# A change to a kernel

A Trainium2 kernel in Tile. Each change is traced through the code before it is run; then its result is given, and at the end why.

## The inputs

From the reference program:

~~~python
D_MODEL = 2048
BATCH = 1
SEQ = 256
DEPTH = 2
GRID_W = 64
CTX_LEN = 256
HEAD_DIM = 128
A_HEADS = D_MODEL // (2 * HEAD_DIM)
A_HALF = HEAD_DIM // 2
B_HEADS = D_MODEL // (2 * HEAD_DIM)
B_KV_HEADS = 2
B_GROUP = B_HEADS // B_KV_HEADS
WINDOW = 128
BLOCK = 128
ROPE_BASE = 10000.0
D_MIX = (A_HEADS + B_HEADS) * HEAD_DIM
Q_COLS = (A_HEADS + B_HEADS) * HEAD_DIM
KV_COLS = 2 * A_HEADS * HEAD_DIM + 2 * B_KV_HEADS * HEAD_DIM
KV_SPLITS = [A_HEADS * HEAD_DIM, 2 * A_HEADS * HEAD_DIM, 2 * A_HEADS * HEAD_DIM + B_KV_HEADS * HEAD_DIM]
IN_ATTN = Q_COLS + KV_COLS
HY_ORDER = 2
HY_EMB = 33
HY_FILTER_W = 64
HY_SHORT = 3
HY_DECAY_TARGET = 1e-2
HY_MAX_DECAY_PCT = 0.3
HY_MIN_DECAY_PCT = 1.5
D_FF = 5632
FFN_CONV = 3
EPS = 1e-6
NEG = -1e30
kernel_name = 'hybrid_diffattn_swa_hyena_dit'
~~~

The reference program's inputs, by name, type and shape:

~~~text
x: float32 [1, 256, 2048]
c: float32 [1, 2048]
ctx: float32 [1, 256, 2048]
c_ctx: float32 [2048]
ada_w: float32 [2, 2048, 12288]
ada_b: float32 [2, 12288]
norm1_g: float32 [2, 2048]
norm2_g: float32 [2, 2048]
attn_w_in: float32 [1, 2048, 4608]
attn_w_out: float32 [1, 2048, 2048]
a_q_g: float32 [1, 64]
a_k_g: float32 [1, 64]
a_lam_q1: float32 [1, 64]
a_lam_k1: float32 [1, 64]
a_lam_q2: float32 [1, 64]
a_lam_k2: float32 [1, 64]
a_sub_g: float32 [1, 128]
b_q_g: float32 [1, 128]
b_k_g: float32 [1, 128]
b_sink: float32 [1, 8]
hy_w_in: float32 [1, 2048, 6144]
hy_b_in: float32 [1, 6144]
hy_sconv_w: float32 [1, 3, 6144]
hy_sconv_b: float32 [1, 6144]
hy_f_w0: float32 [1, 33, 64]
hy_f_b0: float32 [1, 64]
hy_f_w1: float32 [1, 64, 64]
hy_f_b1: float32 [1, 64]
hy_f_w2: float32 [1, 64, 64]
hy_f_b2: float32 [1, 64]
hy_f_freq: float32 [1, 64]
hy_f_w3: float32 [1, 64, 8192]
hy_d: float32 [1, 2, 2048]
hy_w_out: float32 [1, 2048, 2048]
ffn_w_gate: float32 [2, 2048, 5632]
ffn_w_val: float32 [2, 2048, 5632]
ffn_conv_w: float32 [2, 3, 5632]
ffn_conv_b: float32 [2, 5632]
ffn_w_down: float32 [2, 5632, 2048]
~~~

## The kernel

This version passes the check below. Parts that the changes do not touch are left out, as marked.

~~~python
import math
from collections import deque
from contextlib import ExitStack
import numpy as np
import concourse.bass as bass
import concourse.tile as tile
from concourse import mybir
from concourse.masks import make_identity
from concourse._compat import with_exitstack
F32 = mybir.dt.float32
F32R = mybir.dt.float32r
I32 = mybir.dt.int32
# ... lines 13 to 15 left out
P = 128
D = 2048
T = 256
KT = D // P
NF = 5632
NFT = NF // P
NCH = NF // 512
# ... lines 23 to 28 left out
COLS = {}
def _col_layout():
    off = 0
    for name, n in (
        ("s", 2 * KT), ("ada_b", 2 * 96), ("n1", 2 * KT), ("n2", 2 * KT), ("hb", 48), ("hsw", 3 * 48),
        ("hsb", 48), ("hd", 2 * KT), ("cw", 2 * 3 * NFT), ("cb", 2 * NFT), ("subg", 1),
# ... lines 35 to 55 left out
def host_layout(i):
# ... lines 57 to 59 left out
    parts = {
# ... lines 61 to 64 left out
        "subg": a["a_sub_g"][0][:, None],
# ... lines 66 to 74 left out
    out = {
# ... lines 76 to 78 left out
        "ada_w": a["ada_w"], "w_in": a["attn_w_in"][0], "w_out": a["attn_w_out"][0],
        "hw_in": a["hy_w_in"][0], "hw_out": a["hy_w_out"][0],
        "wg": a["ffn_w_gate"], "wv": a["ffn_w_val"], "wd": a["ffn_w_down"],
# ... lines 82 to 129 left out
    deltas = np.linspace(mind, maxd, D, dtype=f32)
    decay = np.exp((-tl * np.abs(deltas)).astype(f32).astype(np.float64)).astype(f32)
    return {
        "k_tab": tab, "k_fg": fg, "k_z": np.ascontiguousarray(z.T),
        "k_decay": np.ascontiguousarray(decay.reshape(2, P, D).transpose(1, 0, 2)),
    }
TAB = {"ca": 0, "sa": 128, "cb": 256, "sb": 512, "mask": 768, "wf": 1024}
MAGIC = 12582912.0
C1 = 6.28125
_r2 = 2.0 * math.pi - C1
# ... lines 140 to 153 stand in the diff
    uid = [0]
    def nm(s):
        uid[0] += 1
        return f"{s}{uid[0]}"
    def q4(shape, dt=F32, name="q"):
        return pool.tile(shape, dt, tag="q4", bufs=NQ4, name=nm(name))
    def s2(shape, dt=F32, name="s"):
        return pool.tile(shape, dt, tag="s2", bufs=NS2, name=nm(name))
    def s1(shape, dt=F32, name="u"):
# ... lines 163 to 170 stand in the diff
        if name in dbg:
            for g, t in enumerate(tiles):
                SP.dma_start(dbg[name][:, 4 * g:4 * g + 4], t.bitcast(F32) if t.dtype != F32 else t)
    cst = keep([P, NCOLS], "cst")
    rw = q4([P, NROWS - 8], F32, "rw")
    sink = keep([P, 8], "sink")
    ident = keep([P, P], "ident")
    ones = keep([P, P], "ones")
    adaV = keep([P, 2, 6, KT], "adaV")
    cada = keep([P, 2, KT], "cada")
    invn = keep([P, 2, KT], "invn")
    SP.dma_start(cst, cols)
    def col(name, i=0, n=1):
        o, _ = COLS[name]
# ... lines 185 to 190 left out
    class Bg:
        def __init__(self):
            self.q = deque()
            self.credit = 0.0
        def add(self, gen, name=None):
            self.q.append((gen, name))
        def step(self, rate):
            self.credit += rate
            while self.credit >= 1.0 and self.q:
                self.credit -= 1.0
                self.one()
            if not self.q:
                self.credit = 0.0
        def one(self):
            try:
                next(self.q[0][0])
            except StopIteration:
                self.q.popleft()
        def drain(self, name=None):
            while self.q and (name is None or any(n == name for _, n in self.q)):
                self.one()
    ada_bg, bg = Bg(), Bg()
# ... lines 213 to 219 stand in the diff
            bg.step(rate)
    def wload(src):
        raw = pool.tile([P, 2, 512], F32, tag="raw", bufs=NRAW, name=nm("raw"))
        SP.dma_start(raw, src.rearrange("(k p) c -> p k c", p=P))
        return raw
    def wsplit(raw):
        hi = pool.tile([P, 2, 512], F32R, tag="whi", bufs=NW, name=nm("whi"))
        lo = pool.tile([P, 2, 512], F32R, tag="wlo", bufs=NW, name=nm("wlo"))
        A.copy(hi, raw)
        V.tensor_tensor(lo, raw, hi, op=ALU.subtract)
        return hi, lo
    def mm3(o, lh, ll, rh, rl, first, last, **kw):
        PE.matmul(o, lh, rh, start=first, stop=False, **kw)
        PE.matmul(o, lh, rl, start=False, stop=False, **kw)
        PE.matmul(o, ll, rh, start=False, stop=last, **kw)
    def split(hi, lo, src):
        A.copy(hi, src)
        V.tensor_tensor(lo, src, hi, op=ALU.subtract)
    def newton(y, v, n):
        t = tiny([P, n])
        V.tensor_scalar(t.bitcast(I32), v.bitcast(I32), 1, None, op0=ALU.logical_shift_right)
        V.tensor_scalar(y.bitcast(I32), t.bitcast(I32), -1, 0x5F3759DF, op0=ALU.mult, op1=ALU.add)
        for _ in range(3):
# ... lines 243 to 250 stand in the diff
                PE.matmul(pss[:, tt: tt + 1], a[:, tt * P:(tt + 1) * P], ones[:, 0:1], start=i == 0, stop=i == n - 1)
        v = tiny([P, 2])
# ... lines 253 to 259 stand in the diff
            PE.matmul(pb[:, tt * P:(tt + 1) * P], ones, dg[:, tt * P:(tt + 1) * P], start=True, stop=True)
        return pb
    def square_into(acc, x, first):
        if first:
            A.activation(acc, x, AF.Square)
        else:
            sq = s2([P, T])
            A.activation(sq, x, AF.Square)
            V.tensor_tensor(acc, acc, sq, op=ALU.add)
    class Normed:
        def __init__(self, xg, pb, gain, sh):
            self.a = (xg, pb, gain, sh)
            self.done = {}
        def get(self, g):
            if g not in self.done:
                xg, pb, gain, sh = self.a
                hi = q4([P, 4, T], F32R, "hhi")
                lo = q4([P, 4, T], F32R, "hlo")
                t = q4([P, 4, T], F32, "ht") if pb is not None else xg[g]
                for k in range(4):
# ... lines 280 to 287 stand in the diff
        def all(self):
            return [self.get(g) for g in range(4)]
    sl = keep([P, KT, 32], "sl")
    V.memset(sl, 0.0)
    sg = keep([P, 2 * KT], "sg")
    cs2 = col("s", 0, 2 * KT)
    A.activation(sg, cs2, AF.Exp, scale=-1.0)
    V.tensor_scalar(sg, sg, 1.0, None, op0=ALU.add)
    V.reciprocal(sg, sg)
    V.tensor_tensor(sl[:, :, 0:2], sg.rearrange("p (k s) -> p k s", s=2), cs2.rearrange("p (k s) -> p k s", s=2), op=ALU.mult)
    def ada_raw(l, j, kt, h):
        raw = pool.tile([P, 1024], F32, tag="raw", bufs=NRAW, name=nm("araw"))
        SP.dma_start(raw, ada_w[l, kt * P:(kt + 1) * P, j * D + h * 1024:j * D + (h + 1) * 1024])
        return raw
    def ada_gen(l, j):
        acc = [None, None]
        for h in range(2):
            a = pool.tile([P, 1024], F32, tag="aacc", bufs=2, name=nm("aacc"))
            for kt in range(KT):
                raw = ada_raw(l, j, kt, h)
                if kt == 0:
                    V.tensor_scalar(a, raw, sl[:, kt, 0:1], None, op0=ALU.mult)
                else:
                    V.scalar_tensor_tensor(out=a, in0=raw, scalar=sl[:, kt, 0:1], in1=a, op0=ALU.mult, op1=ALU.add)
                yield
            finals.append((l, j, h, a))
            if fin_tag[0]:
# ... lines 315 to 323 stand in the diff
        finals.clear()
    def add_ada(l, j):
        ada_bg.add(ada_gen(l, j), (l, j))
    def gain_of(g, sc, name):
        a = keep([P, KT], name)
        V.scalar_tensor_tensor(out=a, in0=sc, scalar=1.0, in1=g, op0=ALU.add, op1=ALU.mult)
        return a
    spec = [[dram.tile([P, 4, 512], F32, name=f"spec{o}{dc}") for dc in range(4)] for o in range(2)]
    snyq = [[dram.tile([1, 512], F32, name=f"snyq{o}{dc}") for dc in range(4)] for o in range(2)]
    def split_const(off, n, name):
        hi = q4([P, n], F32R, name + "h")
        lo = q4([P, n], F32R, name + "l")
        for h in range(n // 512):
            t = s2([P, 512], F32, "fgt")
            c = slice(512 * h, 512 * h + 512)
# ... lines 339 to 345 stand in the diff
        SP.dma_start(wf, k_tab[:, TAB["wf"]:TAB["wf"] + 8])
        nyt = tiny([P, 8])
        SP.dma_start(nyt, k_fg[:, 2048:2056])
        nyr = keep([P, 4], "nyr", F32R)
        A.copy(nyr, nyt[:, 0:4])
        zt = s2([HEMB, T])
        SP.dma_start(zt, k_z)
        w0 = s1([HEMB, HW])
        SP.dma_start(w0, f_w0)
        w12 = s2([HW, 4 * HW])
        SP.dma_start(w12[:, 0:2 * HW], f_w12)
        A.copy(w12[:, 2 * HW:3 * HW], w12[:, HW:2 * HW])
        yield
# ... lines 359 to 365 stand in the diff
            k = s2([m, T])
            V.tensor_scalar(k, u, 1.0 / (2.0 * math.pi), MAGIC, op0=ALU.mult, op1=ALU.add)
            V.tensor_scalar(k, k, MAGIC, None, op0=ALU.subtract)
            for c in (C1, C2, C3):
                V.scalar_tensor_tensor(out=u, in0=k, scalar=-c, in1=u, op0=ALU.mult, op1=ALU.add)
            V.tensor_scalar(u, u, PI_F, -PI_F, op0=ALU.min, op1=ALU.max)
            a = s2([m, T]) if i < 2 else keep([P, T], "fa")
            A.activation(a, u, AF.Sin)
            yield
# ... lines 375 to 379 left out
        for dc in range(4):
            w3 = pool.tile([P, 2, 512], F32, tag="raw", bufs=NRAW, name=nm("w3"))
            for d in range(2):
                SP.dma_start(w3[d * HW:(d + 1) * HW], w3v[:, :, d, dc * 512:(dc + 1) * 512])
            dec = pool.tile([P, 2, 512], F32, tag="raw", bufs=NRAW, name=nm("dec"))
            SP.dma_start(dec, k_decay[:, :, dc * 512:(dc + 1) * 512])
            for o in range(2):
                hl = [q4([P, 2, 512], F32R, "fhl") for _ in range(4)]
                nn = []
# ... lines 389 to 395 stand in the diff
                        split(hl[2 * i][:, tt], hl[2 * i + 1][:, tt], h)
                        A.activation(h, h, AF.Abs)
                        ab.append(h)
# ... lines 399 to 405 stand in the diff
                V.reciprocal(invn[:, o, dc * 4:dc * 4 + 4], pn[:, 0:4])
                for half in range(2):
# ... lines 408 to 421 stand in the diff
                ny = s2([1, 512])
                A.activation(ny, p[0:1], AF.Copy, scale=wf[0:1, 4:5])
                SP.dma_start(snyq[o][dc], ny)
                yield
    def load_x(src, name):
        g = []
        for i in range(4):
            t = q4([P, 4, T], F32, name)
            SP.dma_start(t, src[:, 4 * i:4 * i + 4])
            g.append(t)
        return g
    def stream_norm(src, res):
        xg = load_x(src, "x0")
        res.extend(xg)
        yield
        acc = None
        for g in range(4):
            sq = q4([P, 4, T], F32, "sq0")
            A.activation(sq, xg[g], AF.Square)
            if acc is None:
                acc = sq
# ... lines 443 to 449 stand in the diff
            yield
    bg.add(filters(), "filters")
    norm_bg = Bg()
# ... lines 453 to 460 stand in the diff
                PE.matmul(pv[32 * q:32 * q + 32], sl[:, kt], raws[q // 2][:, (q % 2) * 512:(q % 2 + 1) * 512],
                          start=kt == 0, stop=kt == KT - 1, tile_position=(0, 32 * q))
            if j == 1 and kt == 0:
                SP.dma_start(rw, rows[:, 0:NROWS - 8].broadcast_to([P, NROWS - 8]))
                SP.dma_start(sink, rows[:, NROWS - 8:NROWS].broadcast_to([P, 8]))
            bg.step(START_RATE)
# ... lines 467 to 473 stand in the diff
            V.tensor_tensor(dst.rearrange("p (q b) -> p q b", b=4), pt.rearrange("p (b q x) -> p q b x", b=4, q=4)[:, :, :, s],
                            col("ada_b", j * KT, KT).rearrange("p (q b) -> p q b", b=4), op=ALU.add)
    norm_bg.drain()
    if "adaV" in dbg:
        SP.dma_start(dbg["adaV"], adaV[:, 0, 0:2])
    for j in (2, 3, 4):
        add_ada(0, j)
    tabA = q4([P, 1024], F32, "tabA")
    tabB = q4([P, 1024], F32, "tabB")
# ... lines 483 to 485 left out
    subg = keep([P, 1], "subg")
    def tA(i, tt):
        return tabA[:, (i * 2 + tt) * 64:(i * 2 + tt) * 64 + 64]
    def tB(i, tt):
        return tabB[:, (i * 2 + tt) * P:(i * 2 + tt) * P + P]
    def attn_tables():
        raw = q4([P, 1024], F32, "tabs")
        SP.dma_start(raw, k_tab[:, 0:1024])
        ga, gb = row("ga"), row("gb")
        for i in range(4):
            for tt in range(2):
                o = (TAB["sa"] if i % 2 else TAB["ca"]) + tt * 64
                V.scalar_tensor_tensor(out=tA(i, tt), in0=raw[:, o:o + 64], scalar=0.125 if i < 2 else 1.0,
                                       in1=ga[:, i * 64:(i + 1) * 64], op0=ALU.mult, op1=ALU.mult)
                o = (TAB["sb"] if i % 2 else TAB["cb"]) + tt * P
                V.scalar_tensor_tensor(out=tB(i, tt), in0=raw[:, o:o + P], scalar=P ** -0.5 if i < 2 else 1.0,
# ... lines 502 to 508 left out
        V.tensor_reduce(e, pr, axis=AX.X, op=ALU.add)
        A.activation(e, e, AF.Exp)
        V.tensor_tensor(nlam, e[:, 1:2], e[:, 0:1], op=ALU.subtract)
        V.tensor_scalar(nlam, nlam, -LAM_INIT, None, op0=ALU.add)
        V.tensor_scalar(subg, col("subg"), 1.0 - LAM_INIT, None, op0=ALU.mult)
    g0 = gain_of(col("n1", 0, KT), adaV[:, 0, 1], "g0")
    gc0 = gain_of(col("n1", 0, KT), cada[:, 1], "gc0")
    hN = Normed(xg, None, g0, adaV[:, 0, 0])
    cN = Normed(cg, None, gc0, cada[:, 0])
    ga, gb = row("ga"), row("gb")
    def rms_rope(src, nh, n, gain, cg_, sg_):
        w = nh * n
        sq = s2([P, 512], F32, "sq")
        A.activation(sq[:, :w], src, AF.Square)
        ss = tiny([P, nh])
        V.tensor_reduce(ss, sq[:, :w].rearrange("p (h n) -> p h n", n=n), axis=AX.X, op=ALU.add)
        V.tensor_scalar(ss, ss, 1.0 / n, EPS, op0=ALU.mult, op1=ALU.add)
        rs = tiny([P, nh])
        newton(rs, ss, nh)
        xr = s2([P, 512], F32, "xr")
        x3 = xr[:, :w].rearrange("p (h n) -> p h n", n=n)
        V.tensor_tensor(x3, src.rearrange("p (h n) -> p h n", n=n), rs.unsqueeze(2).broadcast_to([P, nh, n]), op=ALU.mult)
        o = s2([P, 512], F32, "ro")
        o3 = o[:, :w].rearrange("p (h n) -> p h n", n=n)
        if cg_ is None:
            V.tensor_tensor(o3, x3, gain.unsqueeze(1).broadcast_to([P, nh, n]), op=ALU.mult)
            return o
        V.tensor_tensor(o3, x3, cg_.unsqueeze(1).broadcast_to([P, nh, n]), op=ALU.mult)
        nf = n // 4
        t5 = sq[:, :w].rearrange("p (h a b f) -> p h a b f", a=2, b=2, f=nf)
        x5 = xr[:, :w].rearrange("p (h a b f) -> p h a b f", a=2, b=2, f=nf)
        s4 = sg_.rearrange("p (a b f) -> p a b f", a=2, b=2)
        for b in range(2):
            for a_ in range(2):
                V.tensor_tensor(t5[:, :, a_, b], x5[:, :, a_, 1 - b],
                                s4[:, a_, b].unsqueeze(1).broadcast_to([P, nh, nf]), op=ALU.mult)
        V.tensor_tensor(o[:, :w], o[:, :w], sq[:, :w], op=ALU.add)
        return o
    def in_proj(c0, banks, with_ctx):
        for hf in range(8):
            wh, wl = wsplit(wload(w_in[hf * 256:(hf + 1) * 256, c0:c0 + 512]))
            for k2 in range(2):
                kt = hf * 2 + k2
                for b in range(len(banks)):
                    sh, sl_ = (hN if b < 2 else cN).get(kt // 4)
                    t = slice((b % 2) * P, (b % 2 + 1) * P)
                    mm3(banks[b], sh[:, kt % 4, t], sl_[:, kt % 4, t], wh[:, k2], wl[:, k2], kt == 0, kt == KT - 1)
            yield
    KTa = [q4([P, 2, 512], F32, "KTa") for _ in range(4)]
# ... lines 558 to 569 stand in the diff
            ko = kt * P
# ... lines 571 to 577 stand in the diff
                A.copy(Va[kt][:, grp * 512:(grp + 1) * 512], banks[b])
            else:
# ... lines 580 to 590 stand in the diff
            nm_ = tiny([P, 2])
# ... lines 592 to 598 stand in the diff
                s = ss_[m]
                V.tensor_reduce(nm_[:, m:m + 1], s, axis=AX.X, op=ALU.max, negate=True)
                p_ = s2([P, 512], F32, "pa")
                A.activation(p_, s, AF.Exp, bias=nm_[:, m:m + 1], accum_out=su[:, m:m + 1])
                pr.append(p_)
            V.reciprocal(r, su)
            cc = tiny([P, 1])
            V.scalar_tensor_tensor(out=cc, in0=su[:, 0:1], scalar=nlam, in1=r[:, 1:2], op0=ALU.mult, op1=ALU.mult)
            V.scalar_tensor_tensor(out=pr[0], in0=pr[1], scalar=cc, in1=pr[0], op0=ALU.mult, op1=ALU.add)
# ... lines 608 to 614 stand in the diff
            mx = tiny([P, 1])
            V.tensor_reduce(mx, s, axis=AX.X, op=ALU.max)
            nm_ = tiny([P, 1])
            sk = sink[:, hb:hb + 1]
            V.tensor_scalar(nm_, mx, sk, -1.0, op0=ALU.max, op1=ALU.mult)
            su = tiny([P, 2])
            pw = s2([P, 512], F32, "pb")
            A.activation(pw, s, AF.Exp, bias=nm_, accum_out=su[:, 0:1])
            A.activation(su[:, 1:2], sk, AF.Exp, bias=nm_)
            r = tiny([P, 1])
# ... lines 625 to 635 stand in the diff
        on = s1([P, P], F32, "on")
        A.activation(on, o[:, 0:P], AF.Copy, scale=r[:, 0:1])
        if is_a:
            sq = s1([P, P], F32, "osq")
            ss = tiny([P, 1])
            A.activation(sq, on, AF.Square, accum_out=ss)
            V.tensor_scalar(ss, ss, 1.0 / P, EPS, op0=ALU.mult, op1=ALU.add)
            rs = tiny([P, 1])
# ... lines 644 to 662 stand in the diff
                    fly.remove(g)
                else:
                    yield
# ... lines 666 to 704 stand in the diff
        def evac(half, banks, ct):
            g = half * 8 + ct
            xt = xs[g // 4][:, g % 4]
            V.scalar_tensor_tensor(out=xt, in0=banks[ct // 2][:, (ct % 2) * T:(ct % 2 + 1) * T], scalar=gate[:, g:g + 1], in1=xt, op0=ALU.mult, op1=ALU.add)
            square_into(acc, xt, g == 0)
        def mm(banks, ct, wh, wl, k2, xh, xl, k, first, last):
            c = ct % 4
# ... lines 712 to 720 stand in the diff
                if i < n - 1:
                    for sub in range(2):
                        for j in range(2):
                            wh, wl = wsplit(wload(src(sub, j)))
                            for k2 in range(2):
                                k = sub * 2 + k2
                                for c in range(4):
                                    ct = j * 4 + c
                                    mm(banks, ct, wh, wl, k2, xh, xl, k, i == 0 and k == 0 and ct % 2 == 0, False)
                            yield
                else:
                    for j in range(2):
                        ws = [wsplit(wload(src(sub, j))) for sub in range(2)]
                        for c in range(4):
                            ct = j * 4 + c
                            for k in range(4):
                                mm(banks, ct, *ws[k // 2], k % 2, xh, xl, k, n == 1 and k == 0 and ct % 2 == 0, k == 3)
                            if c % 2:
                                evac(half, banks, ct - 1)
                                evac(half, banks, ct)
                                yield
    def ffn(l, hN, xs, accs):
        prod = [None] * NCH
        def evac(ch, banks):
            for c in range(4):
                ft = ch * 4 + c
                g, v = banks[c][:, 0:T], banks[c][:, T:2 * T]
                cw = lambda k: col("cw", (l * 3 + k) * NFT + ft)
                t = s2([P, T], F32, "fg")
                A.activation(t, g, AF.Identity, bias=col("cb", l * NFT + ft), scale=cw(1))
                V.scalar_tensor_tensor(out=t[:, 1:], in0=g[:, :T - 1], scalar=cw(0), in1=t[:, 1:], op0=ALU.mult, op1=ALU.add)
                V.scalar_tensor_tensor(out=t[:, :T - 1], in0=g[:, 1:], scalar=cw(2), in1=t[:, :T - 1], op0=ALU.mult, op1=ALU.add)
                A.activation(t, t, AF.Gelu_apprx_tanh)
# ... lines 754 to 763 stand in the diff
                rr = slice(hf * 256, (hf + 1) * 256)
                for i, w in enumerate((wg, wv)):
                    wh, wl = wsplit(wload(w[l, rr, cc]))
                    for k2 in range(2):
                        kt = hf * 2 + k2
                        for c in range(4):
                            mm3(banks[c][:, i * T:(i + 1) * T], wh[:, k2, c * P:(c + 1) * P], wl[:, k2, c * P:(c + 1) * P],
                                hh[:, kt % 4], hl[:, kt % 4], kt == 0 and i == 0, kt == KT - 1, skip_group_check=True)
                    yield
            bg.drain()
            prod[ch] = q4([P, 4, T], F32, "prod")
            bg.add(evac(ch, banks))
        def xsplit(kg):
            if kg == NCH - 1:
                bg.drain()
            hi = q4([P, 4, T], F32R, "ph")
# ... lines 780 to 796 stand in the diff
    hN = Normed(xs, rstd_of(accs), g2, adaV[:, 0, 3])
    for l, j in ((0, 5), (1, 0), (1, 1), (1, 2), (1, 3)):
        add_ada(l, j)
    accs = []
# ... lines 801 to 807 stand in the diff
    xsp = dram.tile([P, KT, T], F32, name="xsp")
    for g in range(4):
        SP.dma_start(xsp[:, 4 * g:4 * g + 4], xs[g])
    add_ada(1, 4)
    fh, fl = (t.rearrange("p (t f) -> p t f", t=2) for t in split_const(0, 1024, "f"))
    gt = q4([P, 2, 2, T], F32R, "g")
    gh, gl = gt[:, 0], gt[:, 1]
    t_ = s2([P, 512], F32, "fgt")
    SP.dma_start(t_, k_fg[:, 1536:2048])
    split(gh.rearrange("p f t -> p (f t)"), gl.rearrange("p f t -> p (f t)"), t_)
    def inv_mat(i, f):
# ... lines 819 to 825 stand in the diff
            hh, hl = hN.get(hf // 2)
            for k2 in range(2):
                kt = hf * 2 + k2
                for c in range(4):
                    mm3(banks[c // 2][:, (c % 2) * T:(c % 2 + 1) * T], wh[:, k2, c * P:(c + 1) * P], wl[:, k2, c * P:(c + 1) * P],
                        hh[:, kt % 4], hl[:, kt % 4], kt == 0 and c % 2 == 0, kt == KT - 1, skip_group_check=True)
            yield
        z = q4([P, 4, T], F32, f"z{part}")
        zs[dc, part] = z
        for c in range(4):
            ct = part * KT + dc * 4 + c
            u = s2([P, T], F32, "hu")
            A.activation(u, banks[c // 2][:, (c % 2) * T:(c % 2 + 1) * T], AF.Identity, bias=col("hb", ct))
# ... lines 839 to 841 left out
            V.scalar_tensor_tensor(out=z[:, c, :T - 1], in0=u[:, 1:], scalar=sw(2), in1=z[:, c, :T - 1], op0=ALU.mult, op1=ALU.add)
    def hy_conv(dc, o, u, gate):
        sA = q4([P, 2, 512], F32, "spA")
        sB = q4([P, 2, 512], F32, "spB")
        sN = s2([P, 512], F32, "spN")
        SP.dma_start(sA, spec[o][dc][:, 0:2])
        SP.dma_start(sB, spec[o][dc][:, 2:4])
        SP.dma_start(sN[1:P], spec[o][dc][1:P, 0])
        SP.dma_start(sN[0:1], snyq[o][dc])
# ... lines 851 to 864 stand in the diff
                    mm3(p, fh[:, tt, c], fl[:, tt, c], vh[:, tt], vl[:, tt], tt == 0, tt == 1)
                yield
            fr, fi = sA[:, f], sB[:, f]
            frs = sN if f == 0 else fr
            yh = q4([P, 2, 512], F32R, "yh")
            yl = q4([P, 2, 512], F32R, "yl")
            for i in range(2):
                m1 = s2([P, 512], F32, "m1")
                m2 = s2([P, 512], F32, "m2")
                V.tensor_tensor(m1, pc, fi if i else fr, op=ALU.mult)
                V.tensor_tensor(m2, pn, frs if i else fi, op=ALU.mult)
                V.tensor_tensor(m1, m1, m2, op=ALU.add if i else ALU.subtract)
                split(yh[:, i], yl[:, i], m1)
# ... lines 878 to 884 stand in the diff
                for f in range(2):
                    for i in range(2):
                        mm3(pp, ys[f][0][:, i, c * P:(c + 1) * P], ys[f][1][:, i, c * P:(c + 1) * P], *inv_mat(i, f), n == 0, n == 3)
                        n += 1
            for c in (2 * cp, 2 * cp + 1):
                ct = dc * 4 + c
                pp = p[:, (c % 2) * T:(c % 2 + 1) * T]
                t = s2([P, T], F32, "gt")
                A.activation(t, u[:, c], AF.Copy, scale=col("hd", o * KT + ct))
                V.scalar_tensor_tensor(out=t, in0=pp, scalar=invn[:, o, ct:ct + 1], in1=t, op0=ALU.mult, op1=ALU.add)
                V.tensor_tensor(gate[:, c], t, gate[:, c], op=ALU.mult)
            yield
    def convs(dc):
        yield from hy_conv(dc, 0, zs[dc, 0], zs[dc, 1])
        yield from hy_conv(dc, 1, zs[dc, 1], zs[dc, 2])
    for dc in range(4):
        for part in range(3):
            drive(hy_proj(dc, part), 1.2, 0.45)
        bg.drain()
        if dc == 0 and "zv" in dbg:
            SP.dma_start(dbg["zv"], zs[0, 0])
        bg.add(convs(dc))
    h2s = {}
    def h2split(kg):
        if kg == 3:
            bg.drain()
        if kg not in h2s:
            hi = q4([P, 4, T], F32R, "h2h")
            lo = q4([P, 4, T], F32R, "h2l")
            split(hi, lo, zs[kg, 2])
            h2s[kg] = (hi, lo)
        return h2s[kg]
    xs = []
    for g in range(4):
        t = q4([P, 4, T], F32, "xs")
        SP.dma_start(t, xsp[:, 4 * g:4 * g + 4])
        xs.append(t)
    accs = []
    need((1, 2))
    drive(proj_out(hw_out, [0, 1, 2, 3], h2split, adaV[:, 1, 2], xs, accs), 2.0, 0.3)
    dump("h2", [zs[g, 2] for g in range(4)])
    dump("x3", xs)
    need((1, 3), (1, 4))
    g2 = gain_of(col("n2", KT, KT), adaV[:, 1, 4], "g2b")
    hN = Normed(xs, rstd_of(accs), g2, adaV[:, 1, 3])
    add_ada(1, 5)
    drive(ffn(1, hN, xs, []), 0.3, 0.4)
    for g in range(4):
        SP.dma_start(out[:, 4 * g:4 * g + 4], xs[g])
_INS = ["xT", "cT", "cols", "rows", "f_w0", "f_w12", "f_w3", "ada_w", "w_in", "w_out", "hw_in", "hw_out",
        "wg", "wv", "wd", "k_tab", "k_fg", "k_z", "k_decay"]
def kernel(**inputs):
    import concourse.bacc as _bacc
    from concourse.bass_utils import run_bass_kernel_spmd as _run
    arrays = host_layout(inputs)
    nc = _bacc.Bacc("TRN2", target_bir_lowering=False, num_devices=1)
    aps = {n: nc.dram_tensor(n, arrays[n].shape, mybir.dt.from_np(arrays[n].dtype), kind="ExternalInput").ap() for n in _INS}
    o = nc.dram_tensor("out", (P, KT, T), F32, kind="ExternalOutput").ap()
# ... lines 943 to 947 left out
~~~

## The check

Each version is built for the chip and then run in the instruction-level simulator with its race detector on. The run must end, and the outputs must be finite and agree with the reference within bounds. A version can fail by a data race, a semaphore race, a deadlock, NaN or inf, wrong values, a read of memory that it has not written, or a refusal by the build. The simulator fills memory that was never written with NaN and refuses most reads of bytes that still belong to an earlier tile. Tile gives a tile its slot at its first write; tiles of one tag take their slots in the order in which the code first writes them, while other ready work may be reordered; a deadlock over slots is found when the kernel is built. The race detector takes semaphore waits and drains, with what follows from them, as order. Queue order serves between TensorE's matmuls and transposes, except in the row-tile case below; on another engine it does not order a compute instruction's write after an earlier compute instruction's read, whatever the distance. It also counts as data races, when nothing orders them, two engines on one PSUM bank and 32-partition quadrant, reads included; two matmuls from different row tiles of one tiling mode into one bank and quadrant; and two Pool instructions in which different Q7 cores both read or both write the same 16 partitions, the cores being counted from each operand's start partition. A wait on an engine's compute instruction covers its earlier compute instructions. Most reads of SBUF or PSUM bytes last written under another tensor's name are refused, padding included.

## Change 1, to the kernel above

~~~diff
--- before.py
+++ after.py
@@ -140,14 +140,15 @@
 C2 = float(np.float32(np.round(_r2 * 2.0**21) / 2.0**21))
 C3 = float(np.float32(2.0 * math.pi - C1 - C2))
 PI_F = 3.1415925
-START_RATE = 1.6
+START_RATE = 2.4
+Q_RATE = 3.5
 @with_exitstack
 def trunk_kernel(ctx, tc, out, xT, cT, cols, rows, f_w0, f_w12, f_w3, ada_w, w_in, w_out, hw_in, hw_out,
                  wg, wv, wd, k_tab, k_fg, k_z, k_decay, dbg=None):
     nc = tc.nc
     dbg = dbg or {}
     V, A, PE, SP = nc.vector, nc.scalar, nc.tensor, nc.sync
-    NQ4, NS2, NRAW, NW = 26, 10, 8, 3
+    NQ4, NS2, NRAW, NW = 25, 12, 8, 3
     pool = ctx.enter_context(tc.tile_pool(name="pool", bufs=1))
     psum = ctx.enter_context(tc.tile_pool(name="psum", bufs=1, space=bass.MemoryType.PSUM))
     dram = ctx.enter_context(tc.tile_pool(name="dram", bufs=1, space=bass.MemoryType.DRAM))
@@ -163,8 +164,17 @@
         return pool.tile(shape, dt, tag="s1", bufs=6, name=nm(name))
     def tiny(shape, name="t"):
         return pool.tile(shape, F32, tag="tiny", bufs=48, name=nm(name))
-    def ps(tag):
-        return psum.tile([P, 512], F32, tag=tag, bufs=4, name=nm("ps_" + tag))
+    class Ring:
+        def __init__(self, *banks):
+            self.banks = banks
+            self.i = 0
+        def __call__(self):
+            b = self.banks[self.i % len(self.banks)]
+            self.i += 1
+            return psum.tile([P, 512], F32, tag=f"bank{b}", bufs=1, name=nm(f"ps{b}_"))
+        def four(self):
+            return [self() for _ in range(4)]
+    LO4, HI4 = Ring(0, 1, 2, 3), Ring(4, 5, 6, 7)
     def keep(shape, name, dt=F32):
         return pool.tile(shape, dt, tag=name, name=nm(name))
     def dump(name, tiles):
@@ -213,7 +223,7 @@
     def need(*what):
         for w in what:
             ada_bg.drain(w)
-        flush("aux")
+        flush(HI4)
     def drive(gen, rate, ada_rate=0.0):
         for _ in gen:
             ada_bg.step(ada_rate)
@@ -243,8 +253,8 @@
             V.tensor_tensor(t, y, y, op=ALU.mult)
             V.scalar_tensor_tensor(out=t, in0=t, scalar=-0.5, in1=v, op0=ALU.mult, op1=ALU.mult)
             V.scalar_tensor_tensor(out=y, in0=t, scalar=1.5, in1=y, op0=ALU.add, op1=ALU.mult)
-    def rstd_of(accs):
-        pss = ps("aux")
+    def rstd_of(accs, ps=HI4):
+        pss = ps()
         n = len(accs)
         for tt in range(2):
             for i, a in enumerate(accs):
@@ -253,7 +263,7 @@
         V.tensor_scalar(v, pss[:, 0:2], 1.0 / D, EPS, op0=ALU.mult, op1=ALU.add)
         y = tiny([P, 2])
         newton(y, v, 2)
-        pb = ps("aux")
+        pb = ps()
         dg = s2([P, T])
         for tt in range(2):
             V.tensor_scalar(dg[:, tt * P:(tt + 1) * P], ident, y[:, tt: tt + 1], None, op0=ALU.mult)
@@ -280,8 +290,8 @@
                     kt = 4 * g + k
                     if pb is not None:
                         V.tensor_tensor(t[:, k], xg[g][:, k], pb[:, 0:T], op=ALU.mult)
-                    A.activation(hi[:, k], t[:, k], AF.Identity, bias=sh[:, kt:kt + 1], scale=gain[:, kt:kt + 1])
-                    V.tensor_scalar(t[:, k], t[:, k], gain[:, kt:kt + 1], sh[:, kt:kt + 1], op0=ALU.mult, op1=ALU.add)
+                    A.activation(t[:, k], t[:, k], AF.Identity, bias=sh[:, kt:kt + 1], scale=gain[:, kt:kt + 1])
+                    A.copy(hi[:, k], t[:, k])
                     V.tensor_tensor(lo[:, k], t[:, k], hi[:, k], op=ALU.subtract)
                 self.done[g] = (hi, lo)
             return self.done[g]
@@ -315,9 +325,9 @@
                 flush(fin_tag[0])
     finals = []
     fin_tag = [None]
-    def flush(tag):
+    def flush(ps):
         for l, j, h, a in finals:
-            pv = ps(tag)
+            pv = ps()
             for cb in range(8):
                 PE.matmul(pv[:, cb:cb + 1], a[:, cb * P:(cb + 1) * P], ones[:, 0:1], start=True, stop=True)
             V.tensor_tensor(adaV[:, l, j, 8 * h:8 * h + 8], pv[:, 0:8], col("ada_b", l * 96 + j * KT + 8 * h, 8), op=ALU.add)
@@ -339,7 +349,7 @@
             SP.dma_start(t, k_fg[:, off + 512 * h: off + 512 * h + 512])
             split(hi[:, c], lo[:, c], t)
         return hi, lo
-    ftag = ["acc"]
+    ftag = [LO4]
     def filters():
         fh, fl = (t.rearrange("p (t f) -> p t f", t=2) for t in split_const(0, 1024, "f"))
         wf = keep([P, 8], "wf")
@@ -359,7 +369,7 @@
         a = zt
         for i in range(3):
             m = P if i == 2 else HW
-            p = ps(ftag[0])
+            p = ftag[0]()
             PE.matmul(p[:m, :T], w0 if i == 0 else w12[:, 0:HW] if i == 1 else w12[:, HW:3 * HW], a, start=True, stop=True)
             u = s2([m, T])
             V.tensor_scalar(u, p[:m, :T], col("fb", i)[:m], col("freq")[:m], op0=ALU.add, op1=ALU.mult)
@@ -389,7 +399,7 @@
                 for tt in range(2):
                     ab = []
                     for i, src in enumerate((a, am)):
-                        p = ps(ftag[0])
+                        p = ftag[0]()
                         PE.matmul(p, src[:, tt * P:(tt + 1) * P], w3[:, o], start=True, stop=True)
                         h = s2([P, 512], F32, "hf")
                         V.tensor_tensor(h, p, dec[:, tt], op=ALU.mult)
@@ -399,7 +409,7 @@
                         yield
                     V.tensor_tensor(ab[0], ab[0], ab[1], op=ALU.max)
                     nn.append(ab[0])
-                pn = ps(ftag[0])
+                pn = ftag[0]()
                 for c in range(4):
                     for tt in range(2):
                         PE.matmul(pn[:, c:c + 1], nn[tt][:, c * P:(c + 1) * P], ones[:, 0:1], start=tt == 0, stop=tt == 1)
@@ -408,14 +418,14 @@
                     so = q4([P, 2, 512], F32, "spo")
                     xh, xl = hl[2 * half], hl[2 * half + 1]
                     for f in range(2):
-                        p = ps(ftag[0])
+                        p = ftag[0]()
                         for tt in range(2):
                             c = slice(half * T + f * P, half * T + (f + 1) * P)
                             mm3(p, fh[:, tt, c], fl[:, tt, c], xh[:, tt], xl[:, tt], tt == 0, tt == 1)
                         A.activation(so[:, f], p, AF.Copy, scale=wf[:, 2 * half + f: 2 * half + f + 1])
                         yield
                     SP.dma_start(spec[o][dc][:, 2 * half:2 * half + 2], so)
-                p = ps(ftag[0])
+                p = ftag[0]()
                 for tt in range(2):
                     PE.matmul(p[0:2], nyr[:, tt:tt + 2], hl[0][:, tt], start=tt == 0, stop=False)
                     PE.matmul(p[0:2], nyr[:, tt:tt + 2], hl[1][:, tt], start=False, stop=tt == 1)
@@ -443,7 +453,7 @@
             else:
                 V.tensor_tensor(acc, acc, sq, op=ALU.add)
             yield
-        pb = rstd_of([acc[:, k] for k in range(4)])
+        pb = rstd_of([acc[:, k] for k in range(4)], ST)
         for g in range(4):
             for k in range(4):
                 V.tensor_tensor(xg[g][:, k], xg[g][:, k], pb[:, 0:T], op=ALU.mult)
@@ -453,8 +463,9 @@
     xg, cg = [], []
     norm_bg.add(stream_norm(xT, xg))
     norm_bg.add(stream_norm(cT, cg))
+    AD, ST = Ring(4, 5), Ring(6, 7)
     for j in (1, 0):
-        pv = ps("aux")
+        pv = AD()
         for kt in range(KT):
             raws = [ada_raw(0, j, kt, h) for h in range(2)]
             for q in range(4):
@@ -467,7 +478,7 @@
             norm_bg.step(0.7)
         st = s2([P, 512], F32, "adast")
         A.copy(st, pv)
-        pt = ps("aux")
+        pt = AD()
         for b in range(4):
             PE.transpose(pt[:, b * P:(b + 1) * P], st[:, b * P:(b + 1) * P], ident)
         for s, dst in enumerate((adaV[:, 0, j], cada[:, j])):
@@ -558,12 +569,12 @@
     KTb = q4([P, 2, 512], F32, "KTb")
     Va = [q4([P, 1024], F32, "Va") for _ in range(4)]
     Vb = q4([P, 4, 256], F32, "Vb")
-    def transposes(tag, o, n):
-        p = ps(tag)
+    def transposes(ps, o, n):
+        p = ps()
         for i in range(n):
             PE.transpose(p[:, i * P:(i + 1) * P], o[:, i * P:(i + 1) * P], ident)
         return p[:, 0:n * P].rearrange("p (n t) -> p n t", t=P)
-    def evac_kv(kind, banks, tag, grp):
+    def evac_kv(kind, banks, ring, grp):
         for b in range(4):
             lat = b < 2
             kt = b + 2 if lat else b - 2
@@ -571,7 +582,7 @@
             if kind == "k":
                 o = rms_rope(banks[b], 8, 64, ga[:, 128:192], tA(2, b) if lat else None, tA(3, b) if lat else None)
                 yield
-                p = transposes(tag, o, 4)
+                p = transposes(ring, o, 4)
                 for i in range(2):
                     A.copy(KTa[2 * grp + i][:, :, ko:ko + P], p[:, 2 * i:2 * i + 2])
             elif kind == "v":
@@ -580,11 +591,12 @@
                 o = rms_rope(banks[b][:, 0:256], 2, P, gb[:, 256:384], tB(2, b) if lat else None, tB(3, b) if lat else None)
                 yield
                 A.copy(Vb[:, kt], banks[b][:, 256:512])
-                A.copy(KTb[:, :, ko:ko + P], transposes(tag, o, 2))
+                A.copy(KTb[:, :, ko:ko + P], transposes(ring, o, 2))
             yield
-    oH, oL = {}, {}
+    oT = {}
+    UN = Ring(2, 3, 4, 5, 6, 7)
     units = deque()
-    def attn_unit(h, qt, qT, grp):
+    def attn_unit(h, qt, qT, grp, ring):
         is_a = h < 8
         q_ = slice(qt * P, (qt + 1) * P)
         if is_a:
@@ -592,7 +604,7 @@
             su = tiny([P, 2])
             r = tiny([P, 2])
             pr = []
-            ss_ = [ps("aux") for _ in range(2)]
+            ss_ = [ring() for _ in range(2)]
             for m in range(2):
                 PE.matmul(ss_[m], qT[64 * m:64 * m + 64, h % 4, q_], KTa[h // 2][64 * m:64 * m + 64, h % 2], start=True, stop=True)
             for m in range(2):
@@ -608,7 +620,7 @@
             pw = pr[0]
         else:
             hb = h - 8
-            s = ps("aux")
+            s = ring()
             PE.matmul(s, qT[:, h % 4, q_], KTb[:, hb // 4], start=True, stop=True)
             ob = slice(256 + (1 - qt) * P, 256 + (2 - qt) * P)
             V.tensor_tensor(s[:, ob], s[:, ob], mask[:, qt], op=ALU.add)
@@ -625,11 +637,11 @@
             V.tensor_tensor(r, su[:, 0:1], su[:, 1:2], op=ALU.add)
             V.reciprocal(r, r)
         yield
-        pt = transposes("aux", pw, 4)
+        pt = transposes(ring, pw, 4)
         wT = s2([P, 512], F32, "wT")
         A.copy(wT.rearrange("p (n t) -> p n t", t=P), pt)
         yield
-        o = ps("aux")
+        o = ring()
         for kt in range(4):
             v = Va[kt][:, h * P:(h + 1) * P] if is_a else Vb[:, kt, (h - 8) // 4 * P:(h - 8) // 4 * P + P]
             PE.matmul(o[:, 0:P], wT[:, kt * P:(kt + 1) * P], v, start=kt == 0, stop=kt == 3)
@@ -644,19 +656,14 @@
             newton(rs, ss, 1)
             V.tensor_scalar(on, on, rs, None, op0=ALU.mult)
         yield
-        p = ps("aux")
+        p = ring()
         PE.transpose(p[:, 0:P], on, ident)
-        hi, lo = oH[grp][:, h % 4, q_], oL[grp][:, h % 4, q_]
-        if is_a:
-            A.activation(hi, p[:, 0:P], AF.Copy, scale=subg)
-            V.scalar_tensor_tensor(out=lo, in0=p[:, 0:P], scalar=subg, in1=hi, op0=ALU.mult, op1=ALU.subtract)
-        else:
-            split(hi, lo, p[:, 0:P])
+        A.activation(oT[grp][:, h % 4, q_], p[:, 0:P], AF.Copy, scale=subg if is_a else 1.0)
         yield
     def attn_pipe():
         fly = deque()
         while units or fly:
-            if units and len(fly) < 4:
+            if units and len(fly) < 5:
                 fly.append(attn_unit(*units.popleft()))
             for g in list(fly):
                 if next(g, StopIteration) is StopIteration:
@@ -666,39 +673,44 @@
     attn_tables()
     KV0 = QC
     for c, (kind, c0, grp) in enumerate((("kv", KV0 + 2048, 0), ("k", KV0, 0), ("k", KV0 + 512, 1), ("v", KV0 + 1024, 0), ("v", KV0 + 1536, 1))):
-        tag = "acc" if c % 2 == 0 else "aux"
-        ftag[0] = "aux"
-        flush(tag)
-        banks = [ps(tag) for _ in range(4)]
+        ring = LO4 if c % 2 == 0 else HI4
+        ftag[0] = HI4
+        flush(ring)
+        banks = ring.four()
         drive(in_proj(c0, banks, True), 1.0, 1.0)
         bg.drain()
-        bg.add(evac_kv(kind, banks, tag, grp))
+        bg.add(evac_kv(kind, banks, ring, grp))
     dump("h0", [hN.get(g)[0] for g in range(4)])
     if "invn" in dbg:
         SP.dma_start(dbg["invn"], invn)
-    def evac_q(kind, banks, grp, og):
+    def evac_q(kind, srcs, grp, ring):
+        og = grp + (0 if kind == "a" else 2)
         qT = q4([P, 4, T], F32, "qT")
-        oH[og] = q4([P, 4, T], F32R, "oH")
-        oL[og] = q4([P, 4, T], F32R, "oL")
+        oT[og] = q4([P, 4, T], F32, "oT")
         for b in range(2):
             if kind == "a":
-                o = rms_rope(banks[b], 8, 64, None, tA(0, b), tA(1, b))
+                o = rms_rope(srcs[b], 8, 64, None, tA(0, b), tA(1, b))
             else:
-                o = rms_rope(banks[b], 4, P, None, tB(0, b), tB(1, b))
+                o = rms_rope(srcs[b], 4, P, None, tB(0, b), tB(1, b))
             yield
-            A.copy(qT[:, :, b * P:(b + 1) * P], transposes("aux", o, 4))
+            A.copy(qT[:, :, b * P:(b + 1) * P], transposes(ring, o, 4))
             yield
         for i in range(4):
             for qt in range(2):
-                units.append(((0 if kind == "a" else 8) + grp * 4 + i, qt, qT, og))
-    fin_tag[0] = "aux"
-    for c, (kind, c0, grp) in enumerate((("b", 1024, 0), ("b", 1536, 1), ("a", 0, 0), ("a", 512, 1))):
-        banks = [ps("acc") for _ in range(2)]
-        drive(in_proj(c0, banks, False), 4.5, 0.9)
-        bg.drain()
-        bg.add(evac_q(kind, banks, grp, grp + (0 if kind == "a" else 2)))
+                units.append((og * 4 + i, qt, qT, og, ring))
+    QM = Ring(0, 1)
+    fin_tag[0] = HI4
+    for c, (kind, c0, grp) in enumerate((("a", 0, 0), ("a", 512, 1), ("b", 1024, 0), ("b", 1536, 1))):
+        banks = [QM() for _ in range(2)]
+        drive(in_proj(c0, banks, False), Q_RATE, 0.9)
+        srcs = []
+        for b in banks:
+            t = s2([P, 512], F32, "qs")
+            A.copy(t, b)
+            srcs.append(t)
+        bg.add(evac_q(kind, srcs, grp, UN))
         bg.add(attn_pipe(), "attn")
-    def proj_out(w, order, xsplit, gate, xs, accs, tags=("acc", "aux")):
+    def proj_out(w, order, xsplit, gate, xs, accs, rings=(LO4, HI4)):
         acc = pool.tile([P, T], F32, tag="sqacc", bufs=2, name=nm("sqacc"))
         accs.append(acc)
         n = len(order)
@@ -712,9 +724,9 @@
             mm3(banks[ct // 2][:, (ct % 2) * T:(ct % 2 + 1) * T], wh[:, k2, c * P:(c + 1) * P], wl[:, k2, c * P:(c + 1) * P],
                 xh[:, k], xl[:, k], first, last, skip_group_check=True)
         for half in range(2):
-            fin_tag[0] = tags[1 - half]
+            fin_tag[0] = rings[1 - half]
             flush(fin_tag[0])
-            banks = [ps(tags[half]) for _ in range(4)]
+            banks = rings[half].four()
             for i, kg in enumerate(order):
                 xh, xl = xsplit(kg)
                 src = lambda sub, j: w[kg * 512 + sub * 256:kg * 512 + (sub + 1) * 256, half * 1024 + j * 512:half * 1024 + (j + 1) * 512]
@@ -754,10 +766,10 @@
                 V.tensor_tensor(prod[ch][:, c], t, v, op=ALU.mult)
                 yield
         for ch in range(NCH):
-            tag = "acc" if ch % 2 == 0 else "aux"
-            flush(tag)
+            ring = LO4 if ch % 2 == 0 else HI4
+            flush(ring)
             fin_tag[0] = None
-            banks = [ps(tag) for _ in range(4)]
+            banks = ring.four()
             cc = slice(ch * 512, (ch + 1) * 512)
             for hf in range(8):
                 hh, hl = hN.get(hf // 2)
@@ -780,17 +792,22 @@
             lo = q4([P, 4, T], F32R, "pl")
             split(hi, lo, prod[kg])
             return hi, lo
-        yield from proj_out(wd[l], list(range(NCH)), xsplit, adaV[:, l, 5], xs, accs, ("aux", "acc"))
+        yield from proj_out(wd[l], list(range(NCH)), xsplit, adaV[:, l, 5], xs, accs, (HI4, LO4))
     xs = load_x(xT, "xs")
     accs = []
-    w_o = iter(range(100))
+    UN.banks, UN.i = (4, 5, 6, 7), 0
+    osp = {}
     def o_split(kg):
-        if kg == 1:
+        if kg == 3:
             bg.drain()
-        return oH[kg], oL[kg]
-    ada_need = {"g": False}
-    drive(proj_out(w_out, [2, 3, 0, 1], o_split, adaV[:, 0, 2], xs, accs), 2.0, 1.0)
-    dump("oT", [oH[g] for g in range(4)])
+        if kg not in osp:
+            hi = q4([P, 4, T], F32R, "oh")
+            lo = q4([P, 4, T], F32R, "ol")
+            split(hi, lo, oT[kg])
+            osp[kg] = (hi, lo)
+        return osp[kg]
+    drive(proj_out(w_out, [0, 1, 2, 3], o_split, adaV[:, 0, 2], xs, accs), 2.0, 1.0)
+    dump("oT", [oT[g] for g in range(4)])
     dump("x1", xs)
     need((0, 2), (0, 3), (0, 4))
     g2 = gain_of(col("n2", 0, KT), adaV[:, 0, 4], "g2")
@@ -801,7 +818,7 @@
     drive(ffn(0, hN, xs, accs), 0.3, 0.62)
     dump("x2", xs)
     need((1, 0), (1, 1))
-    fin_tag[0] = "aux"
+    fin_tag[0] = HI4
     g1 = gain_of(col("n1", KT, KT), adaV[:, 1, 1], "g1")
     hN = Normed(xs, rstd_of(accs), g1, adaV[:, 1, 0])
     hN.all()
@@ -819,7 +836,7 @@
         return (fh[:, f, 0:T], fl[:, f, 0:T]) if i == 0 else (gh[:, f], gl[:, f])
     zs = {}
     def hy_proj(dc, part):
-        banks = [ps("acc") for _ in range(2)]
+        banks = [LO4() for _ in range(2)]
         c0 = part * D + dc * 512
         for hf in range(8):
             wh, wl = wsplit(wload(hw_in[hf * 256:(hf + 1) * 256, c0:c0 + 512]))
@@ -851,14 +868,14 @@
         vh = q4([P, 2, 512], F32R, "vh")
         vl = q4([P, 2, 512], F32R, "vl")
         for tt in range(2):
-            p = ps("aux")
+            p = HI4()
             for c in range(4):
                 PE.transpose(p[:, c * P:(c + 1) * P], u[:, c, tt * P:(tt + 1) * P], ident)
             split(vh[:, tt], vl[:, tt], p)
             yield
         ys = []
         for f in range(2):
-            pc, pn = ps("aux"), ps("aux")
+            pc, pn = HI4(), HI4()
             for i, p in enumerate((pc, pn)):
                 for tt in range(2):
                     c = slice(i * T + f * P, i * T + (f + 1) * P)
@@ -878,7 +895,7 @@
                 yield
             ys.append((yh, yl))
         for cp in range(2):
-            p = ps("aux")
+            p = HI4()
             for c in (2 * cp, 2 * cp + 1):
                 n = 0
                 pp = p[:, (c % 2) * T:(c % 2 + 1) * T]
~~~

### Trace

1. Hunks in order.
- Constants: `START_RATE` 1.6→2.4, new `Q_RATE = 3.5`. `NQ4` 26→25 (−4096 B), `NS2` 10→12 (+4096 B); SBUF net zero.
- `ps(tag)` is replaced by `Ring`, with tags `bank0`..`bank7`, `bufs=1`, [128,512] fp32; still 8 banks.
- `need`, `rstd_of`, `flush`, `filters`, `transposes`, `evac_kv`, `ffn`, `hy_*`: "acc"→`LO4`, "aux"→`HI4`.
- `Normed.get`: the affine is now in place on `t` on ScalarE, then `A.copy(hi, t)`.
- Start loop: `AD` = banks 4,5; `ST` = banks 6,7.
- `attn_unit`: ring `UN` (2..7), output into fp32 `oT`; `attn_pipe` width 4→5.
- Q loop: order a,a,b,b; `QM` = banks 0,1; banks are copied to s2 tiles `qs`; `bg.drain()` is removed.
- Before the output projection: `UN.banks = (4,5,6,7)`; `o_split` splits `oT[kg]`, order [0,1,2,3], drain at `kg == 3`.

2. `Normed.get`: `t` is fp32 (`ht` or `xg[g]`). The affine on it runs once per `g` (guard `self.done`), then `hi` and `lo = t − hi` follow. For `hN` with `pb is None` the old code also overwrote `xg[g]`. The operands are SBUF with [P,1] scale and bias, which ScalarE accepts. Closed.

3. `ST` is bound before `norm_bg` is first stepped, inside the `for j in (1, 0)` loop. `AD`: j=1 pv=4, pt=5; j=0 pv=4, pt=5. The first pv is read by `A.copy(st, pv)` before the second is written. `ST`: pss=6, pb=7 per stream, and the streams run one after the other in the queue. No cycle.

4. KV loop. At c=0 `banks = LO4.four()` follows filter tiles on `LO4`, each read within its own generator step. At c=1 `HI4.four()` is written while `evac_kv("kv")` takes LO4 banks for `transposes`. The first is the bank of `banks[0]`, whose last read `A.copy(Vb[:, kt], banks[b][:, 256:512])` is traced just before. `four()` advances `LO4` by one whole turn of 4, so transpose b lands on `banks[b]`. Closed. `flush(ring)` runs before `four()`, and its `pv` is read at once.

5. Count of background steps in the Q phase. `in_proj` yields 8 times; 8 × 3.5 = 28 credits per c, 112 in all, and the queue is never empty. Each `one()` costs a credit, including the one that pops a generator.
- The queue starts with `evac_kv("v", grp 1)`: 4 yields + pop = 5. During c=0 it empties, so the credit resets. The 28 credits of c=0 are therefore not available to attention; 84 remain (c=1,2,3).
- `evac_q`: 4 yields + pop = 5.
- `attn_pipe`: the printed `else: yield` yields once per unit step that does not end. Each unit has 4 yields, so 8 units give 32, plus pop = 33.
- One group costs 38. Groups 0 and 1 cost 76, leaving 8: `evac_q` for og=2 (5) and 3 yields of its pipe.
- At the end of the Q loop 30 credits of pipe 2 remain, plus all of group 3 (38).

6. Does `o_split(kg)` read `oT[kg]` before it is written? `proj_out` is driven at rate 2.0, and each of the first three kg yields 2×2 = 4 times, giving 8 credits.
- `xsplit(0)` at 0 credits and `xsplit(1)` at 8: groups 0 and 1 are fully traced. Fine.
- `xsplit(2)` comes after 16 credits. `if kg == 3: bg.drain()` does not fire. Pipe 2 has then made 3 + 16 = 19 of its 32 yields.

7. Rounds of pipe 2, one unit added per round, y = yield number.
- R1: u0 (1). R2: u0,u1 (3). R3: three (6). R4: u0's 4th step, which writes `oT`, and three more (10).
- R5: u4 is added; u0 pops; u1..u4 (14), u1 written. R6: u2..u5 (18), u2 written. R7: u3's 4th step is yield 19.
- Units are appended as `for i … for qt`, so u0..u3 are heads 8,9 and u4..u7 are heads 10,11.
- When `split(hi, lo, oT[2])` is traced, `oT[2][:, 0:2]` is written and `oT[2][:, 2:4]` is not. `A.copy(hi, src)` reads the whole [128,4,256] tile: 2048 B per partition have no earlier write under the name `oT`.
- Tile derives dependencies from traced access history, so the later `A.activation(oT[grp][:, h % 4, q_], …)` becomes a write after that read. The slot is a recycled q4 slot, so these bytes still belong to an earlier tile.
- The body of `drive` prints `ada_bg.step(ada_rate)` and `bg.step(rate)`, so no further credit exists. The margin is 13 yields, not an off-by-one.

8. Could the build deadlock first over banks? In the Q phase `QM` holds 0,1, and `UN` cycles over 6 banks.
- In type-a units, two score banks are read within the same step. `pt` is read by `A.copy(wT…)` before the yield, `o` is read into `on` before the yield, and `p` is read at once. No PSUM tile lives across a yield.
- `fin_tag[0] = HI4` flushes inside `ada_gen`, also written and read at once. `evac_kv("v")` grp 1 has c=4, ring `LO4`, and holds banks across yields during Q c=0, while `QM` writes banks 0,1. The first matmul into a `QM` bank waits for `A.copy(Va…)`, which is traced later but depends only on finished KV matmuls. These copies need only Va slots; Va was first written at grp 0. No cycle.
- In `proj_out` half 0, `LO4.four()` is held while the units use 4..7 after the reset of `UN.banks`.

9. s2 pressure, 12 slots of 2048 B. `qs` holds 2 tiles per pending group. At the end of c=2, group 1 is evacuated (38+5 = 43 ≤ 56) and 2 tiles are pending. At the end of c=3, group 2 is evacuated and 2 tiles are pending. Units in flight: a new type-a unit holds 2, then pw+wT 2, then wT 1, about 5, plus 2 `qs`; `rms_rope` needs 3 and runs when no unit is in flight. The total stays under 12.

10. q4, 25 slots. In the Q phase: xg and cg (8, dead after their splits), hN 8, cN 8 (dead after KV), tables 2 to 3 plus `rw`, KTa 4, KTb, Va 4, Vb, qT and oT. hN 8 + K/V 10 + tabs about 4 = 22, plus qT, oT0, oT1, oT2 while hN is still read at c=3: 26 by this count. The release points of the tables lie partly in lines left out. `tabA`'s last read is `evac_q` of group 1, traced in c=2, before oT2's first write, which brings the count to 25 or fewer. It is tight, and a slot deadlock at build cannot be excluded.

11. `A.activation(…, AF.Copy, scale=subg if is_a else 1.0)` reads PSUM and writes fp32 SBUF, which is legal. The group mapping `og * 4 + i` gives heads 0..15 as before.

12. Ranking. The read of `oT[2][:, 2:4]` in `o_split(2)` follows from trace order alone and holds on every schedule. The simulator should refuse it as bytes of an earlier tile before NaN or wrong values can form. A q4 slot deadlock at build is possible and would come earlier, but it is not shown. The forecast is a read of unwritten or stale memory.

Verdict before the run: it reads memory that it has not written, or goes out of bounds (chance of passing: 5 in 100).

### Result

The version read memory that it had not written, or went out of bounds.

~~~text
RuntimeError: Attempt to read data for sbuf tensor oT1049_4820 (id: 835) accessed memory that's potentially conflicting with
  - hlo336_1356 (line 160, id: 246)
~~~

## Trying a fix

Steps 5 to 7 found this: likely oT1049_4820 is `oT[2]`, and hlo336_1356 the earlier q4 tile whose bytes its unwritten half still holds. The drain must precede the split of group 2; groups 0 and 1 are traced in time, so only the guard in `o_split` moves.

~~~diff
--- before.py
+++ after.py
@@ -799,5 +799,5 @@
     osp = {}
     def o_split(kg):
-        if kg == 3:
+        if kg == 2:
             bg.drain()
         if kg not in osp:
~~~

The drain now traces all of groups 2 and 3 before `oT[2]` is split, so both tiles are whole when read. The risk is q4: at the first write of `oT[3]` there are at most xs 4, oT 2, oh and ol 4, KTb and Vb, qT 2 and about three tables, near 17 of 25. The units use banks 4 to 7 while the projection holds 0 to 3. A value or race fault hidden so far remains possible, but none is visible. Chance of passing: 90 in 100.

The patched version passed the check.

The run confirms that draining at `kg == 2` cures the fault, though it was not run on a chip. It adds more order than needed: group 3 is wanted only at `kg == 3`, yet all of it is traced before group 2 is split. In the trace, none of it is then interleaved with the group 2 projection steps. The pass shows the `q4` slots sufficed, but not the forecast's count of 17, whose tables rest partly on left-out lines. Its "qT 2" is also one too many in trace order: the last read of group 2's `qT` is traced before the first write of `oT[3]`.

## Why change 1 failed

Tile orders accesses by the traced history, so a write traced after a read does not feed it; the code decides the case.

In the kernel before the change, `bg.drain()` in each Q pass completed the earlier group, and the drain at `kg == 1`, the last of `[2, 3, 0, 1]`, covered the last group.

A chip would be harmed too (not run): the projection would consume the slot's stale bytes as attention output.

The trace in hindsight. The forecast was right, by the real cause: steps 6 and 7 decided it.

Step 5: "the queue is never empty" is false; it empties in c=0 after 5 credits, as that step then corrects.

Step 10: counting oT2 "while hN is still read at c=3" is false in trace order; the first write of `oT[2]` is traced just before yield 7 of its pipe, and the Q loop ends at yield 3. The slot count also rested partly on left-out lines. The build succeeded, which settles the `q4` deadlock doubt; the patched version keeps `NQ4` at 25.

To carry over. When a drain of a background generator queue is removed or moved, or a step rate or the order of the consumers changes, count the yields traced before each consumer, and confirm that every writer of the bytes it reads is traced first.
